# A change to a kernel

A Trainium2 kernel in raw Bass. Each change is traced through the code before it is run; then its result is given, and at the end why.

## The inputs

From the reference program:

~~~python
D_MODEL = 1024
BATCH = 1
SEQ = 2048
DEPTH = 1
D_MIX = D_MODEL
HG_HEADS = 4
HG_DK = 128
HG_DV = 128
HG_WIDTH = HG_HEADS * HG_DV
HG_CHUNK = 64
AT_HEADS = 8
AT_HEAD_DIM = 64
AT_WIDTH = AT_HEADS * AT_HEAD_DIM
DILATED_PATTERNS = ((128, 1), (512, 4), (2048, 16))
ATT_BLOCK = 128
ROPE_THETA = 10000.0
NORM_EPS = 1e-6
IN_SPLITS = (HG_HEADS * HG_DK, HG_HEADS * HG_DK, HG_WIDTH, HG_WIDTH,
             AT_WIDTH, AT_WIDTH, AT_WIDTH, AT_WIDTH)
IN_COLS = sum(IN_SPLITS)
kernel_name = "hgrn2_dilated_attn_parallel_hybrid"
_drawn_inputs = setup_inputs
def setup_inputs(seed: int = 0) -> dict:
    key = jax.random.key(seed)
    ks = jax.random.split(key, 8)
    x = jax.random.normal(ks[0], (BATCH, SEQ, D_MODEL), jnp.float32)
    norm_w = 1.0 + 0.02 * jax.random.normal(ks[1], (DEPTH, D_MODEL), jnp.float32)
    w_in = jax.random.normal(ks[2], (DEPTH, D_MODEL, IN_COLS), jnp.float32) * D_MODEL ** -0.5
    hgrn_lb_logits = 0.5 * jax.random.normal(ks[3], (DEPTH + 1, HG_HEADS * HG_DK), jnp.float32)
    hg_norm_w = 1.0 + 0.02 * jax.random.normal(ks[4], (DEPTH, HG_HEADS * HG_DV), jnp.float32)
    w_out = jax.random.normal(ks[5], (DEPTH, D_MIX, D_MODEL), jnp.float32) * D_MIX ** -0.5
    final_norm_w = 1.0 + 0.02 * jax.random.normal(ks[6], (D_MODEL,), jnp.float32)
    return {"x": x, "norm_w": norm_w, "w_in": w_in, "hgrn_lb_logits": hgrn_lb_logits,
            "hg_norm_w": hg_norm_w, "w_out": w_out, "final_norm_w": final_norm_w}
def setup_inputs(seed=0):
    import zlib
    import numpy as np
    out = dict(_drawn_inputs(seed))
    spreads = {}
    factors = {'norm_w': 4.613, 'hgrn_lb_logits': 2.71, 'hg_norm_w': 7.514, 'final_norm_w': 2.738}
    for name, (base, spread) in spreads.items():
        noise = np.random.default_rng([zlib.crc32(name.encode()), seed]).standard_normal(out[name].shape)
        drawn = base * np.exp(spread * noise) if base else spread * noise
        out[name] = __import__('jax').numpy.asarray(drawn.astype(out[name].dtype))
    for name, factor in factors.items():
        out[name] = (out[name] * factor).astype(out[name].dtype)
    return out
~~~

## The kernel

This version passes the check below. Parts that the changes do not touch are left out, as marked.

~~~python
import itertools
from contextlib import ExitStack
import numpy as np
import concourse.bass as bass
from concourse import mybir
F32 = mybir.dt.float32
F32R = mybir.dt.float32r
I32 = mybir.dt.int32
ALU = mybir.AluOpType
ACT = mybir.ActivationFunctionType
P = 128
SEQ, D = 2048, 1024
KT_N = D // P
TILES = SEQ // P
HG_UNITS, AT_UNITS = 4, 4
DENSE = HG_UNITS
AT_BLOCKS = AT_UNITS * 4
AT_TILES = AT_UNITS * 16
HG_PIECES = 4 * (2 * HG_UNITS + 3)
# ... lines 20 to 23 left out
NEAR_SLOTS = 3
FAR_SLOTS = 6
AT_SLOTS = 3
MX_SLOTS = 4
BLOCKS = 4
BT = SEQ // BLOCKS
CH = BT // P
HD = 64
# ... lines 32 to 34 left out
MASKED = -1e30
# ... lines 36 to 47 left out
    return sum(k == kind for k, _ in HG_STEPS[:HG_STEPS.index(("T", tile))])
# ... lines 49 to 55 left out
def filler_bank(kind, n):
    if n == 0 and kind != "Z":
        return 0 if kind == "A" else 7
    index = 3 * n + {"A": -1, "B": 0, "Z": 4}[kind]
    return 7 if index % 2 else 0
def far_slot(tile, kk):
    n = tile // CH
    full, g = n // BLOCKS, n % BLOCKS
    return full * CH * 10 + CH * (g * (g + 1) // 2) + (tile % CH) * (g + 1) + kk
def far_runs(tile):
    runs, kk, many = [], 0, tile // CH % BLOCKS + 1
# ... lines 67 to 73 left out
def build(nc, x, w_groups, w_units, w_out, norm_w, gate_g, lb_logits, final_w, rope, near_mask, far_mask, tri_masks, out):
    vg_dram = nc.dram_tensor("values_gates", (HG_UNITS, SEQ, GC), F32, kind="Internal").ap()
# ... lines 76 to 81 stand in the diff
        def at(name, start, shape, dt=F32):
            return nc.alloc_sbuf_tensor_at(name, [P] + list(shape), dt, offset=BASE + 4 * start)
        def sem(name):
            return ctx.enter_context(nc.semaphore(name))
        bank = [ctx.enter_context(nc.psum_tensor(f"bank{i}", [P, 512], F32)) for i in range(8)]
        U_HI, U_LO, W_AT, STAGE, IDENT, SG, VG, ROOM_AT, NW = 0, 16384, 32768, 40960, 41984, 42112, 42368, 42880, 57040
# ... lines 88 to 93 left out
        ident = at("ident", IDENT, [P])
# ... lines 95 to 101 left out
            def take(self, *shape):
                n = int(np.prod(shape))
                a = room[:, self.at:self.at + n]
                self.at += n
                assert self.at <= ROOM, self.at
                if len(shape) == 2:
                    a = a.rearrange("p (a b) -> p a b", a=shape[0])
                elif len(shape) == 3:
                    a = a.rearrange("p (a b c) -> p a b c", a=shape[0], b=shape[1])
                return a
# ... lines 112 to 130 left out
        p.at = r.at - 2 * CH * GC - 2 * CH
        xt = [p.take(D) for _ in range(2)]
        p2 = Room()
        p2.at = (3 * P + 2 * HG_UNITS + 2 + 3 * HG_UNITS + 16 + (HG_UNITS + 1) * P + P)
# ... lines 135 to 141 left out
        pT = [at(f"pT{s}", W_AT + 2048 + 512 * s, [4, P]) for s in range(3)]
        p_near = at("p_near", W_AT + 2048 + 1536, [2, 2 * P])
        near_m = at("near_m", SG, [2 * P])
        o_nf = at("o_nf", VG, [2, BT])
        spot = [VG + 2 * BT]
        def take(name, shape, dt=F32):
            where = spot[0]
            spot[0] += int(np.prod(shape))
            assert spot[0] <= NW, spot[0]
            return at(name, where, shape, dt), where
        ks = [take(f"ks{h}", [SEQ], F32R)[0] for h in range(2)]
        qd = [take(f"qd{s}", [2, BT], F32R)[0] for s in range(Q_SLOTS)]
        t1, t1_at = take("t1", [BT])
        r1, _ = take("r1", [BT])
# ... lines 156 to 162 stand in the diff
        far_m, _ = take("far_m", [BT])
        gate, _ = take("gate", [BT])
        st_near = [take(f"st_near{s}", [CH, 4])[0] for s in range(2)]
# ... lines 166 to 171 stand in the diff
        spot2 = [U_LO]
        def late(name, shape, dt=F32):
# ... lines 174 to 191 left out
        lo_done, vz_ready, sig_done = sem("lo_done"), sem("vz_ready"), sem("sig_done")
# ... lines 193 to 203 left out
        a_ready, b_ready, z_ready = sem("a_ready"), sem("b_ready"), sem("z_ready")
        a_read, b_read, th_done = sem("a_read"), sem("b_read"), sem("th_done")
        z_done, roped, qk_hi = sem("z_done"), sem("roped"), sem("qk_hi")
        qk_lo, ks_landed, tab_landed = sem("qk_lo"), sem("ks_landed"), sem("tab_landed")
        qd_landed = [sem(f"qd_landed{h}") for h in range(2)]
        mask_landed, s_ready, s_taken = sem("mask_landed"), sem("s_ready"), sem("s_taken")
        e_done, pt_mm, pt_near_far1 = sem("e_done"), sem("pt_mm"), sem("pt_near_far1")
        pt_far0, pv_mm, o_read = sem("pt_far0"), sem("pv_mm"), sem("o_read")
        nv_landed = [sem(f"nv_landed{s}") for s in range(NEAR_SLOTS)]
        fv_landed = [sem(f"fv_landed{s}") for s in range(2)]
# ... lines 214 to 220 stand in the diff
        mlo_done, y_ready, hsum_done = sem("mlo_done"), sem("y_ready"), sem("hsum_done")
        hsq_done, frs_done, fin_done = sem("hsq_done"), sem("frs_done"), sem("fin_done")
# ... lines 223 to 225 left out
        at_landed = [sem(f"at_landed{i}") for i in range(AT_SLOTS)]
# ... lines 227 to 233 left out
        def fillers(tile, first, many):
            at_ = AHEAD + 6 * tile + first
            return fill[at_:at_ + many]
        def dst_of(piece):
# ... lines 238 to 241 left out
            if piece < HG_PIECES + 2:
                kind, half = 2, piece - HG_PIECES
            else:
                kind, half = divmod((piece - HG_PIECES - 2) % 6, 2)
            st_ = stage[piece % 2][:, :, :].rearrange("p a b -> p (a b)").rearrange("p (k c) -> p k c", k=4)
            rows = slice(4 * half, 4 * half + 4)
            if kind == 2:
# ... lines 249 to 257 stand in the diff
        def vz_bank(t, beside):
            return {"prologue": (bank[7], bank[0]), "hgrn": (bank[7], bank[4]), "dense": (bank[1], bank[2])}[beside][t % 2]
        def unit_pieces(v):
            first = HG_PIECES + 2 + 6 * (v - 1)
            return range(first, first + 6)
# ... lines 263 to 265 left out
        def _(sp):
            def after(semaphore, value):
                sp.wait_ge(semaphore, value)
                if not isinstance(value, int):
                    sp.sem_inc(passed_sp, 1)
# ... lines 271 to 341 left out
            def load_mixed(t):
                sp.dma_start(mx[t % MX_SLOTS][:, :], mixed_dram[t * P:(t + 1) * P, :]).then_inc(mx_landed[t % MX_SLOTS], 16)
            def load_residual(t):
                sp.dma_start(xr[t % MX_SLOTS][:, :], x[t * P:(t + 1) * P, :]).then_inc(xr_landed[t % MX_SLOTS], 16)
            def load_attended(t):
                sp.dma_start(at_in[t % AT_SLOTS][:, :, :],
# ... lines 348 to 354 stand in the diff
                sp.dma_start(tab[:, :, :], rope[n % BLOCKS]).then_inc(tab_landed, 16)
            def load_unit_piece(piece):
                v, rest = (0, 4 + piece - HG_PIECES) if piece < HG_PIECES + 2 else divmod(piece - HG_PIECES + 4, 6)
                after(lo_done, piece - 1)
                sp.dma_start(stage[piece % 2][:, :, :].rearrange("p a b -> p (a b)"), w_units[v, rest]).then_inc(w_landed[piece % 2], 16)
# ... lines 360 to 371 left out
            def gather_queries(n, h):
                for z in range(2):
                    src = turned[z][32 * h:32 * h + 32, :, :].bitcast(F32).rearrange("p a b -> p (a b)")
                    sp.dma_start(qd[(2 * n + h) % Q_SLOTS][64 * z:64 * z + 64, :, :].bitcast(F32).rearrange("p a b -> p (a b)"),
                                 src[:, None, :].to_broadcast([32, 2, 2 * BT])).then_inc(qd_landed[h], 16)
# ... lines 377 to 383 left out
            for t in range(TILES):
                phase1_store(DENSE + 1, t, True)
                if t == 4:
# ... lines 387 to 389 left out
                    gather_queries(0, 1)
                    load_table(1)
            for z in range(2):
                after(vg_stored[z], (DENSE + 1) * 128)
# ... lines 394 to 416 stand in the diff
                    if T == 2 * TILES - 2:
                        for z in range(2):
# ... lines 419 to 434 stand in the diff
                                 st_far[n % 2][:, :, :].rearrange("p a b -> p (a b)")).then_inc(stat_stored, 16)
                if T == AT_TILES - 2:
                    after(z_ready, AT_BLOCKS)
                    sp.dma_start(fw[:, :], final_w).then_inc(fw_landed, 16)
                    for t in range(MX_SLOTS):
                        load_mixed(t)
                        load_residual(t)
# ... lines 442 to 453 stand in the diff
                load_attended(t)
                if t >= MX_SLOTS:
                    after(mT_mm, t + 1 - MX_SLOTS)
                    load_mixed(t)
                    after(hsum_done, t + 1 - MX_SLOTS)
                    load_residual(t)
# ... lines 460 to 465 stand in the diff
            after(fin_stored[0], TILES // 2 * 16)
            after(fin_stored[1], TILES // 2 * 16)
        @block.tensor
        def _(pe):
# ... lines 470 to 563 left out
            def filler_matmuls(kind, n, part):
                v, b = divmod(n, BLOCKS)
                bk = bank[filler_bank(kind, n)]
# ... lines 567 to 597 left out
            def filler(kind, n, part):
                for _ in filler_matmuls(kind, n, part):
                    pass
# ... lines 601 to 618 left out
            def scores(T, beside):
# ... lines 620 to 636 left out
                for h in range(2):
# ... lines 638 to 640 left out
                    for z in range(2):
                        last = nc.tensor.matmul(bank[2 + h][:, 0:P * (g + 1)], q[h][:, z, j::CH], keys, start=(z == 0), stop=(z == 1))
                        if z == 1:
                            last.then_inc(s_ready, 1)
                        next(beside, None)
                for _ in beside:
                    pass
            def turn_near_far0(T):
                g = T // CH % BLOCKS
# ... lines 650 to 657 stand in the diff
                                                   p_near[:, h, kk * P:(kk + 1) * P], ident[:, :])
                last.then_inc(pt_mm, 1)
# ... lines 660 to 666 stand in the diff
            def turn_far1(T):
                g = T // CH % BLOCKS
                pe.wait_ge(e_done, 4 * T + 4)
                pe.wait_ge(pt_near_far1, 2 * T + 1)
                for kk in range(g + 1):
                    last = nc.tensor.transpose(bank[4][:, kk * P:(kk + 1) * P], p_far[:, 1, kk * P:(kk + 1) * P], ident[:, :])
                last.then_inc(pt_mm, 1)
# ... lines 674 to 680 stand in the diff
                    pe.wait_ge(nv_landed[s % NEAR_SLOTS], 16 * (s // NEAR_SLOTS + 1))
# ... lines 682 to 688 stand in the diff
                pe.wait_ge(pt_near_far1, 2 * T + 2)
# ... lines 690 to 720 stand in the diff
                for f in fillers(T, 4, 2):
                    filler(*f)
# ... lines 723 to 734 left out
            pe.wait_ge(s_taken, 4 * AT_TILES)
            pe.wait_ge(o_read, AT_TILES)
            pe.wait_ge(z_done, AT_BLOCKS)
            pe.wait_ge(b_read, AT_BLOCKS)
            mixed_transposes(0)
# ... lines 740 to 747 stand in the diff
                for n in range(2):
# ... lines 749 to 756 left out
        def _(act):
# ... lines 758 to 760 left out
            def split_unit_hi(piece):
                hi, _, raw = dst_of(piece)
# ... lines 763 to 831 left out
                hg_unit(u)
# ... lines 833 to 838 stand in the diff
            for i in range(4):
# ... lines 840 to 847 left out
            def exps(T, far):
                n, j = divmod(T, CH)
                g = n % BLOCKS
                lo = P if T % TILES == 0 else 0
                for h in range(2):
                    act.wait_ge(s_taken, 4 * T + 2 * far + h + 1)
                    buf = p_far[:, h, 0:P * (g + 1)] if far else p_near[:, h, lo:]
                    stt = (st_far if far else st_near)[n % 2]
                    nc.scalar.activation(buf, buf, ACT.Exp, scale=-1.0, bias=stt[:, j, h:h + 1],
                                         accum_out=stt[:, j, 2 + h:3 + h]).then_inc(e_done, 1)
            def take_near(T):
# ... lines 859 to 863 left out
                else:
                    nc.scalar.copy(pT[0][:, :, :].rearrange("p a b -> p (a b)"), bank[4][:, :]).then_inc(pt_near_far1, 1)
            def take_far1(T):
                g = T // CH % BLOCKS
                act.wait_ge(pt_mm, 3 * T + 3)
                act.wait_ge(pv_mm, T)
                nc.scalar.copy(pT[2][:, 0:g + 1, :].rearrange("p a b -> p (a b)"), bank[4][:, 0:P * (g + 1)]).then_inc(pt_near_far1, 1)
            def take_output(T):
                n, j = divmod(T, CH)
                act.wait_ge(pv_mm, T + 1)
# ... lines 874 to 881 stand in the diff
                nc.scalar.activation(eb[:, :, :], eb[:, :, :], ACT.Exp).then_inc(exp_comb, 1)
            def out_weights_hi(j):
                act.wait_ge(wo_landed[j], 16)
                rows = slice(2 * (j % 4), 2 * (j % 4) + 2)
                nc.scalar.copy(wo_hi[j // 4][:, rows, :], wo_raw[j // 4][:, rows, :]).then_inc(wo_hi_done, 1)
            for T in range(AT_TILES + 1):
                n, i = divmod(T, CH)
# ... lines 889 to 936 stand in the diff
                        act.wait_ge(y_ready, t - 1)
                    nc.scalar.copy(mT_hi[t % 2][:, 4:8, :], at_in[t % AT_SLOTS][:, :, :])
                    act.wait_ge(mT_mm, t + 1)
                    nc.scalar.copy(mT_hi[t % 2][:, 0:4, :].rearrange("p a b -> p (a b)"), bank[1 + t % 2][:, :]).then_inc(mhi_done, 1)
# ... lines 941 to 946 left out
        def _(pool):
# ... lines 948 to 952 left out
            def split_unit_lo(piece):
                hi, lo, raw = dst_of(piece)
                pool.wait_ge(hi_done, piece + 1)
                nc.gpsimd.tensor_tensor(lo, raw, hi.bitcast(F32), ALU.subtract).then_inc(lo_done, 1)
# ... lines 957 to 1021 left out
                hg_unit(u)
# ... lines 1023 to 1038 stand in the diff
                nc.gpsimd.tensor_tensor(wo_lo[j // 4][:, rows, :], wo_raw[j // 4][:, rows, :], wo_hi[j // 4][:, rows, :].bitcast(F32),
                                        ALU.subtract).then_inc(wo_lo_pool, 1)
# ... lines 1041 to 1055 stand in the diff
                pool.wait_ge(hsq_done, t + 1)
                nc.gpsimd.tensor_scalar(ms_f[:, t:t + 1], ms_f[:, t:t + 1], 1.0 / D, EPS, ALU.mult, ALU.add).then_inc(pool_step, 1)
# ... lines 1058 to 1063 stand in the diff
            def tick(ins):
                count[0] += 1
                ins.then_inc(dve_step, 1)
                return count[0]
            def settle(upto=None):
                dve.wait_ge(dve_step, upto or count[0])
# ... lines 1070 to 1073 left out
            def tt(dst, a_, b_, op=ALU.mult):
                return nc.vector.tensor_tensor(dst, a_, b_, op)
# ... lines 1076 to 1127 left out
            def hg_unit(u):
                for kind, b in HG_STEPS:
# ... lines 1130 to 1200 left out
                    elif kind == "M":
# ... lines 1202 to 1204 left out
                        for l in range(LEVELS):
# ... lines 1206 to 1210 left out
                            half = bank[2 + l % 2][:, 0:BT // 2].rearrange("p (c t) -> p c t", c=CH)
# ... lines 1212 to 1249 left out
            def classes(ap):
                return ap.rearrange("p (m c) -> p c m", c=CH)
            def rope_a(n):
                dve.wait_ge(a_ready, n + 1)
                dve.wait_ge(tab_landed, 16 * (n + 1))
                if n >= 1:
                    dve.wait_ge(ks_landed, 64 * n)
                    dve.wait_ge(qd_landed[0], 32 * n)
                    dve.wait_ge(qd_landed[1], 32 * n)
                bk = bank[filler_bank("A", n)][:, :]
                settle()
# ... lines 1261 to 1280 stand in the diff
                tt(turned[1][:, 1, :], t3[:, :], turned[1][:, 0, :].bitcast(F32), ALU.subtract).then_inc(qk_lo, 1)
            def lows(T, far):
# ... lines 1283 to 1296 left out
            def take_far0(T):
                g = T // CH % BLOCKS
                dve.wait_ge(pt_mm, 3 * T + 2)
                dve.wait_ge(pv_mm, T)
                nc.vector.tensor_copy(pT[1][:, 0:g + 1, :].rearrange("p a b -> p (a b)"), bank[5][:, 0:P * (g + 1)]).then_inc(pt_far0, 1)
            def differences(n):
# ... lines 1303 to 1309 stand in the diff
                tick(tt(ea[:, :, :], top[:, :, :], near[:, :, 0:2], ALU.subtract))
                tt(eb[:, :, :], top[:, :, :], far[:, :, 0:2], ALU.subtract).then_inc(diff_done, 1)
            def mix_weights(n):
                near, far = st_near[n % 2], st_farn[n % 2]
                dve.wait_ge(exp_comb, n + 1)
                tick(tt(den[:, :, :], ea[:, :, :], near[:, :, 2:4]))
                tick(tt(tsum[:, :, :], eb[:, :, :], far[:, :, 2:4]))
                settle()
                tick(tt(den[:, :, :], den[:, :, :], tsum[:, :, :], ALU.add))
# ... lines 1319 to 1342 stand in the diff
            for T in range(AT_TILES):
                n, i = divmod(T, CH)
# ... lines 1345 to 1352 stand in the diff
                                                   op0=ALU.add, op1=ALU.mult).then_inc(z_done, 1)
# ... lines 1354 to 1380 stand in the diff
                    tt(mT_lo[t % 2][:, 4:8, :], at_in[t % AT_SLOTS][:, :, :], mT_hi[t % 2][:, 4:8, :].bitcast(F32), ALU.subtract)
                    tt(mT_lo[t % 2][:, 0:4, :].rearrange("p a b -> p (a b)"), bank[1 + t % 2][:, :],
                       mT_hi[t % 2][:, 0:4, :].rearrange("p a b -> p (a b)").bitcast(F32), ALU.subtract).then_inc(mlo_done, 1)
                if t >= 1 and t - 1 < TILES:
# ... lines 1385 to 1389 left out
                    for q in range(2):
# ... lines 1391 to 1398 stand in the diff
                    if z == 0:
                        dve.wait_ge(fw_landed, 16)
                    nc.vector.scalar_tensor_tensor(out=hh[z % 2][:, :], in0=hh[z % 2][:, :], scalar=rs_f[:, z:z + 1], in1=fw[:, :],
                                                   op0=ALU.mult, op1=ALU.mult).then_inc(fin_done, 1)
def constants():
    half = HD // 2
# ... lines 1405 to 1414 left out
    far = np.where(times > 0, -np.log(np.maximum(times, 1)), -MASKED).astype(np.float32)
# ... lines 1416 to 1422 left out
def kernel(x, norm_w, w_in, hgrn_lb_logits, hg_norm_w, w_out, final_norm_w):
# ... lines 1424 to 1443 left out
    rope, near, far, tri = constants()
# ... lines 1445 to 1462 left out
~~~

## The check

Each version is built for the chip and then run in the instruction-level simulator with its race detector on. The run must end, and the outputs must be finite and agree with the reference within bounds. A version can fail by a data race, a semaphore race, a deadlock, NaN or inf, wrong values, a read of memory that it has not written, or a refusal by the build. The simulator fills memory that was never written with NaN and refuses most reads of bytes that still belong to an earlier tile.

## Change 1, to the kernel above

~~~diff
--- before.py
+++ after.py
@@ -76,6 +76,7 @@
     v_dram = nc.dram_tensor("values", (2, SEQ, GC), F32, kind="Internal").ap()
     mixed_dram = nc.dram_tensor("mixed", (SEQ, D // 2), F32, kind="Internal").ap()
     at_dram = nc.dram_tensor("attended", (D // 2, SEQ), F32, kind="Internal").ap()
+    wt_dram = nc.dram_tensor("mix_weights", (AT_BLOCKS, 2, 2, BT), F32, kind="Internal").ap()
     stat_dram = nc.dram_tensor("far_stats", (AT_BLOCKS, BT * 4), F32, kind="Internal").ap()
     with ExitStack() as ctx:
         BASE = 1152
@@ -156,7 +157,8 @@
         t2, t2_at = take("t2", [BT])
         t3, _ = take("t3", [BT])
         turned = [at("turned0", t1_at, [2, BT], F32R), at("turned1", t2_at, [2, BT], F32R)]
-        tab, _ = take("tab", [2, BT])
+        tab, tab_at = take("tab", [2, BT])
+        wide = at("wide", tab_at, [2, BT])
         far_v, _ = take("far_v", [FAR_SLOTS, P])
         near_v, _ = take("near_v", [NEAR_SLOTS, P])
         p_far, _ = take("p_far", [2, BT])
@@ -166,6 +168,7 @@
         st_far = [take(f"st_far{s}", [CH, 4])[0] for s in range(2)]
         st_farn = [take(f"st_farn{s}", [CH, 4])[0] for s in range(2)]
         top, ea, eb, den, tsum = (take(s, [CH, 2])[0] for s in ("top", "ea", "eb", "den", "tsum"))
+        w16, _ = take("w16", [2, 2, CH])
         wo_hi = [at(f"wo_hi{s}", U_HI + 4096 * s, [KT_N, 512], F32R) for s in range(2)]
         wo_lo = [at(f"wo_lo{s}", U_HI + 8192 + 4096 * s, [KT_N, 512], F32R) for s in range(2)]
         wo_raw = [at(f"wo_raw{s}", U_HI + 8192 + 4096 * s, [KT_N, 512]) for s in range(2)]
@@ -214,7 +217,8 @@
         stat_stored, stat_landed, diff_done = sem("stat_stored"), sem("stat_landed"), sem("diff_done")
         exp_comb, wts_ready, wt_mm = sem("exp_comb"), sem("wts_ready"), sem("wt_mm")
         wt_read, comb_added, comb_done = sem("wt_read"), sem("comb_added"), sem("comb_done")
-        comb_stored = sem("comb_stored")
+        comb_stored, wt_stored, wide_landed = sem("comb_stored"), sem("wt_stored"), sem("wide_landed")
+        weighed, sin_done, k_first, k_second = sem("weighed"), sem("sin_done"), sem("k_first"), sem("k_second")
         wo_landed = [sem(f"wo_landed{s}") for s in range(8)]
         wo_hi_done, wo_lo_pool, wo_lo_dve = sem("wo_hi_done"), sem("wo_lo_pool"), sem("wo_lo_dve")
         fw_landed, mT_mm, mhi_done = sem("fw_landed"), sem("mT_mm"), sem("mhi_done")
@@ -249,9 +253,9 @@
                 return z_hi[:, rows, :], z_lo[:, rows, :], st_
             cols = slice(P * kind, P * kind + P)
             return w_hi[1][:, rows, cols], w_lo[1][:, rows, cols], st_
-        def gather_keys(queue, n):
+        def gather_keys(queue, n, heads=(0, 1)):
             cols = slice((n % BLOCKS) * BT, (n % BLOCKS + 1) * BT)
-            for h in range(2):
+            for h in heads:
                 for z in range(2):
                     queue.dma_start(ks[h][64 * z:64 * z + 64, cols].bitcast(F32),
                                     turned[z][64 + 32 * h:96 + 32 * h, :, :].bitcast(F32)).then_inc(ks_landed, 16)
@@ -348,7 +352,7 @@
                              at_dram.rearrange("(k p) s -> p k s", k=4)[:, :, t * P:(t + 1) * P]).then_inc(at_landed[t % AT_SLOTS], 16)
             def store_output(n):
                 v, b = divmod(n, BLOCKS)
-                sp.dma_start(at_dram[v * P:(v + 1) * P, b * BT:(b + 1) * BT], gate[:, :]).then_inc(comb_stored, 16)
+                sp.dma_start(at_dram[v * P:(v + 1) * P, b * BT:(b + 1) * BT], wide[:, 0, :]).then_inc(comb_stored, 16)
             after(out_stored[0], HG_UNITS * 32 + ONE)
             after(out_stored[1], HG_UNITS * 32 + ONE)
             def load_table(n):
@@ -394,23 +398,60 @@
             load_near(0)
             load_near(1)
             load_far(0)
+            def load_far_stats(n):
+                after(stat_stored, 16 * (n + 1))
+                if n >= 2:
+                    after(wts_ready, n - 1)
+                sp.dma_start(st_farn[n % 2][:, :, :],
+                             stat_dram[n].rearrange("(c t w) -> t c w", c=CH, w=4)).then_inc(stat_landed, 16)
+            def store_weights(n):
+                after(wt_read, n + 1)
+                sp.dma_start(wt_dram[n].rearrange("f h (c t) -> (f h c) t", c=CH), wide[0:16, 0, 0:P]).then_inc(wt_stored, 16)
+            def widen_weights(n):
+                after(wt_stored, 16 * (n + 1))
+                for h in range(2):
+                    sp.dma_start(wide[HD * h:HD * h + HD, :, :], wt_dram[n, :, h, :][None, :, :].to_broadcast([HD, 2, BT]))\
+                        .then_inc(wide_landed, 16)
+            def load_out_weights(j):
+                rows = slice(2 * (j % 4), 2 * (j % 4) + 2)
+                sp.dma_start(wo_raw[j // 4][:, rows, :], w_out[j // 4, :, rows, :]).then_inc(wo_landed[j], 16)
             for T in range(AT_TILES):
                 n, i = divmod(T, CH)
                 v, g = divmod(n, BLOCKS)
-                if i == 3 and n + 1 < AT_BLOCKS:
-                    after(s_ready, 3 * T + 3)
-                    gather_queries(n + 1, 1)
                 if i == 0 and n >= 1:
-                    after(stat_stored, 16 * n)
-                    if n >= 3:
-                        after(wts_ready, n - 2)
-                    sp.dma_start(st_farn[(n - 1) % 2][:, :, :],
-                                 stat_dram[n - 1].rearrange("(c t w) -> t c w", c=CH, w=4)).then_inc(stat_landed, 16)
-                if i == 1 and n + 1 < AT_BLOCKS:
+                    load_far_stats(n - 1)
+                if i == 1 and n >= 1:
+                    store_weights(n - 1)
+                    widen_weights(n - 1)
+                if i == 2 and n + 1 < AT_BLOCKS:
                     after(qk_lo, n + 2)
                     if n >= 1:
                         after(s_ready, 12 * n)
                     gather_queries(n + 1, 0)
+                    if g != 3:
+                        gather_keys(sp, n + 1, (1,))
+                if i == 3 and n + 1 < AT_BLOCKS:
+                    after(s_ready, 3 * T + 2)
+                    gather_queries(n + 1, 1)
+                    if g == 3:
+                        after(s_ready, 3 * T + 3)
+                        gather_keys(sp, n + 1, (1,))
+                if i == 3 and n + 2 < AT_BLOCKS:
+                    after(b_read, n + 2)
+                    if n >= 1:
+                        after(comb_stored, 16 * n)
+                    load_table(n + 2)
+                if v + 1 < AT_UNITS and (g, i) in ((1, 2), (2, 0), (2, 3)):
+                    z = ((1, 2), (2, 0), (2, 3)).index((g, i))
+                    load_unit_piece(unit_pieces(v + 1)[2 * z])
+                    load_unit_piece(unit_pieces(v + 1)[2 * z + 1])
+                if n == AT_BLOCKS - 1 and i < 2:
+                    after(z_ready, AT_BLOCKS)
+                    for j in range(4 * i, 4 * i + 4):
+                        load_out_weights(j)
+                if i == 2 and n >= 1:
+                    after(comb_done, n)
+                    store_output(n - 1)
                 if T >= 1:
                     after(pv_mm, T)
                     load_far(T)
@@ -419,16 +460,6 @@
                             after(vg_stored[z], (DENSE + 2) * 128)
                     if T + 1 < AT_TILES:
                         load_near(T + 1)
-                if i == 1 and n + 2 < AT_BLOCKS:
-                    after(b_read, n + 2)
-                    load_table(n + 2)
-                if i == 2 and n >= 1:
-                    after(comb_done, n)
-                    store_output(n - 1)
-                if v + 1 < AT_UNITS and (g, i) in ((1, 2), (2, 1), (2, 3)):
-                    z = ((1, 2), (2, 1), (2, 3)).index((g, i))
-                    load_unit_piece(unit_pieces(v + 1)[2 * z])
-                    load_unit_piece(unit_pieces(v + 1)[2 * z + 1])
                 if i == 3:
                     after(e_done, 4 * T + 4)
                     sp.dma_start(stat_dram[n].rearrange("(i w) -> i w", i=P),
@@ -442,12 +473,7 @@
             after(comb_stored, 16 * (AT_BLOCKS - 3))
             for t in range(AT_SLOTS):
                 load_attended(t)
-            after(stat_stored, 16 * AT_BLOCKS)
-            after(wts_ready, AT_BLOCKS - 2)
-            sp.dma_start(st_farn[(AT_BLOCKS - 1) % 2][:, :, :],
-                         stat_dram[AT_BLOCKS - 1].rearrange("(c t w) -> t c w", c=CH, w=4)).then_inc(stat_landed, 16)
-            after(comb_done, AT_BLOCKS)
-            store_output(AT_BLOCKS - 1)
+            load_far_stats(AT_BLOCKS - 1)
             for t in range(AT_SLOTS, TILES):
                 after(comb_stored, 16 * (AT_BLOCKS - 3 + t // CH))
                 after(mlo_done, t + 1 - AT_SLOTS)
@@ -460,6 +486,12 @@
                     z = t - MX_SLOTS
                     after(fin_done, z + 1)
                     sp.dma_start(out[z * P:(z + 1) * P, :], hh[z % 2][:, :]).then_inc(fin_stored[z % 2], 16)
+                if t == AT_SLOTS + 2:
+                    store_weights(AT_BLOCKS - 1)
+                    widen_weights(AT_BLOCKS - 1)
+                if t == AT_SLOTS + 4:
+                    after(comb_done, AT_BLOCKS)
+                    store_output(AT_BLOCKS - 1)
             for t in range(TILES - MX_SLOTS, TILES):
                 after(fin_done, t + 1)
                 sp.dma_start(out[t * P:(t + 1) * P, :], hh[t % 2][:, :]).then_inc(fin_stored[t % 2], 16)
@@ -650,8 +682,6 @@
                 lo = 1 if T % TILES == 0 else 0
                 pe.wait_ge(e_done, 4 * T + 2)
                 pe.wait_ge(pt_near_far1, 2 * T)
-                if T >= CH:
-                    pe.wait_ge(wt_read, 2 * (T // CH) - 1)
                 for h in range(2):
                     for kk in range(lo, 2):
                         last = nc.tensor.transpose(bank[4][:, (2 * h + kk) * P:(2 * h + kk + 1) * P],
@@ -660,7 +690,7 @@
                 pe.wait_ge(e_done, 4 * T + 3)
                 pe.wait_ge(pt_far0, T)
                 if T >= CH:
-                    pe.wait_ge(wt_read, 2 * (T // CH))
+                    pe.wait_ge(wt_read, T // CH)
                 for kk in range(g + 1):
                     last = nc.tensor.transpose(bank[5][:, kk * P:(kk + 1) * P], p_far[:, 0, kk * P:(kk + 1) * P], ident[:, :])
                 last.then_inc(pt_mm, 1)
@@ -674,7 +704,9 @@
             def weigh(T):
                 g = T // CH % BLOCKS
                 lo = 1 if T % TILES == 0 else 0
-                pe.wait_ge(o_read, T)
+                if T >= 2:
+                    pe.wait_ge(o_read, T - 1)
+                near_o, far_o = 2 * P * (T % 2), 2 * P * (T % 2) + P
                 pe.wait_ge(pt_near_far1, 2 * T + 1)
                 for kk in range(lo, 2):
                     s = T - 1 + kk
@@ -682,7 +714,7 @@
                 for h in range(2):
                     hs = slice(HD * h, HD * h + HD)
                     for kk in range(lo, 2):
-                        nc.tensor.matmul(bank[6][hs, 0:P], near_v[:, (T - 1 + kk) % NEAR_SLOTS, hs], pT[0][:, 2 * h + kk, :],
+                        nc.tensor.matmul(bank[6][hs, near_o:near_o + P], near_v[:, (T - 1 + kk) % NEAR_SLOTS, hs], pT[0][:, 2 * h + kk, :],
                                          start=(kk == lo), stop=(kk == 1))
                 pe.wait_ge(fv_landed[T % 2], 16 * far_loads(T))
                 pe.wait_ge(pt_far0, T + 1)
@@ -690,31 +722,21 @@
                 for h in range(2):
                     hs = slice(HD * h, HD * h + HD)
                     for kk in range(g + 1):
-                        last = nc.tensor.matmul(bank[6][hs, P:2 * P], far_v[:, far_slot(T, kk) % FAR_SLOTS, hs], pT[1 + h][:, kk, :],
+                        last = nc.tensor.matmul(bank[6][hs, far_o:far_o + P], far_v[:, far_slot(T, kk) % FAR_SLOTS, hs], pT[1 + h][:, kk, :],
                                                 start=(kk == 0), stop=(kk == g))
                 last.then_inc(pv_mm, 1)
-            def spread_weights(n):
+            def turn_weights(n):
                 pe.wait_ge(wts_ready, n + 1)
-                for f, w in enumerate((ea, eb)):
-                    if f == 0:
-                        pe.wait_ge(pt_near_far1, 8 * (n + 1))
-                    else:
-                        pe.wait_ge(pt_far0, 4 * (n + 1))
-                    for j in range(CH):
-                        for h in range(2):
-                            last = nc.tensor.matmul(bank[4 + f][HD * h:HD * h + HD, j * P:(j + 1) * P],
-                                                    w[:, j, h:h + 1].to_broadcast([P, HD]), ident[:, :], start=True, stop=True)
-                    last.then_inc(wt_mm, 1)
+                pe.wait_ge(pt_far0, 4 * (n + 1))
+                nc.tensor.matmul(bank[5][0:16, 0:P], w16[:, :, :, :].rearrange("p f h c -> p (f h c)"), ident[:, :],
+                                 start=True, stop=True).then_inc(wt_mm, 1)
             for T in range(AT_TILES):
                 scores(T, itertools.chain.from_iterable(filler_matmuls(*f) for f in fillers(T, 0, 2)))
-                mixes = T % CH == 1 and T > CH
-                if mixes:
-                    spread_weights(T // CH - 1)
-                    for f in fillers(T, 2, 1):
-                        filler(*f)
+                if T % CH == 1 and T > CH:
+                    turn_weights(T // CH - 1)
                 if T >= 1:
                     turn_near_far0(T - 1)
-                for f in fillers(T, 3, 1) if mixes else fillers(T, 2, 2):
+                for f in fillers(T, 2, 2):
                     filler(*f)
                 if T >= 1:
                     turn_far1(T - 1)
@@ -740,8 +762,8 @@
             for t in range(TILES):
                 if t + 1 < TILES:
                     mixed_transposes(t + 1)
-                if t == 1:
-                    spread_weights(AT_BLOCKS - 1)
+                if t == 2:
+                    turn_weights(AT_BLOCKS - 1)
                 pe.wait_ge(mlo_done, t + 1)
                 if t >= 2:
                     pe.wait_ge(hsum_done, t - 1)
@@ -833,6 +855,7 @@
             hg_unit(HG_UNITS - 1)
             def queries_keys_hi(n):
                 act.wait_ge(roped, n + 1)
+                act.wait_ge(k_second, n + 1)
                 nc.scalar.copy(turned[0][:, 0, :], r1[:, :])
                 nc.scalar.copy(turned[1][:, 0, :], t3[:, :]).then_inc(qk_hi, 1)
             act.wait_ge(vz_ready, (DENSE + 1) * 16)
@@ -874,8 +897,9 @@
                 if T == 0:
                     act.wait_ge(vg_stored[0], (DENSE + 2) * 128)
                     act.wait_ge(vg_stored[1], (DENSE + 2) * 128)
-                act.wait_ge(comb_done, n)
-                nc.scalar.copy(o_nf[:, :, j * P:(j + 1) * P], bank[6][:, 0:2 * P].rearrange("p (f t) -> p f t", f=2)).then_inc(o_read, 1)
+                act.wait_ge(weighed, 2 * n)
+                half = 2 * P * (T % 2)
+                nc.scalar.copy(o_nf[:, :, j * P:(j + 1) * P], bank[6][:, half:half + 2 * P].rearrange("p (f t) -> p f t", f=2)).then_inc(o_read, 1)
             def exp_differences(n):
                 act.wait_ge(diff_done, n + 1)
                 nc.scalar.activation(ea[:, :, :], ea[:, :, :], ACT.Exp)
@@ -889,48 +913,44 @@
                 v, g = divmod(n, BLOCKS)
                 if T >= 1:
                     take_near(T - 1)
+                if T < AT_TILES:
+                    exps(T, 0)
+                if T >= 1:
+                    take_far1(T - 1)
+                if T < AT_TILES:
+                    exps(T, 1)
+                if i == 0 and 1 <= n < AT_BLOCKS:
+                    exp_differences(n - 1)
                 if i == 1 and n + 1 < AT_BLOCKS:
                     queries_keys_hi(n + 1)
-                if T < AT_TILES:
-                    exps(T, 0)
+                if i == 2:
+                    act.wait_ge(z_ready, n + 1)
+                    if n >= 1:
+                        act.wait_ge(comb_done, n)
+                    nc.scalar.activation(gate[:, :], bank[filler_bank("Z", n)][:, :], ACT.Tanh, scale=0.5).then_inc(th_done, 1)
+                for z in {0: (T - 1,), 1: (), 2: (T - 2, T - 1), 3: (T - 1,)}[i]:
+                    if z >= 0:
+                        take_output(z)
+                if i == 2 and g != 3:
+                    act.wait_ge(qk_lo, n + 2)
+                    gather_keys(nc.scalar, n + 1, (0,))
                 if i == 3 and g == 3 and n + 1 < AT_BLOCKS:
                     act.wait_ge(s_ready, 3 * T + 3)
                     act.wait_ge(qk_lo, n + 2)
-                    gather_keys(nc.scalar, n + 1)
-                if T >= 1:
-                    take_far1(T - 1)
-                if i == 0 and 1 <= n < AT_BLOCKS:
-                    exp_differences(n - 1)
-                if T < AT_TILES:
-                    exps(T, 1)
-                if T >= 1:
-                    take_output(T - 1)
-                if i == 1 and g != 3 and n + 1 < AT_BLOCKS:
-                    act.wait_ge(qk_lo, n + 2)
-                    gather_keys(nc.scalar, n + 1)
-                if i == 2:
-                    act.wait_ge(z_ready, n + 1)
-                    if n >= 1:
-                        act.wait_ge(comb_stored, 16 * n)
-                    nc.scalar.activation(gate[:, :], bank[filler_bank("Z", n)][:, :], ACT.Tanh, scale=0.5).then_inc(th_done, 1)
-                if v + 1 < AT_UNITS and (g, i) in ((2, 0), (2, 2), (3, 2)):
-                    z = ((2, 0), (2, 2), (3, 2)).index((g, i))
+                    gather_keys(nc.scalar, n + 1, (0,))
+                if v + 1 < AT_UNITS and (g, i) in ((1, 3), (2, 0), (3, 2)):
+                    z = ((1, 3), (2, 0), (3, 2)).index((g, i))
                     if z < 2:
                         act.wait_ge((a_ready, b_ready)[z], 4 * v + 4)
                     else:
                         act.wait_ge(z_ready, 4 * v + 4)
                     split_unit_hi(unit_pieces(v + 1)[2 * z])
                     split_unit_hi(unit_pieces(v + 1)[2 * z + 1])
-                if T == AT_TILES - 4:
-                    act.wait_ge(z_ready, AT_BLOCKS)
-                    for j in range(8):
-                        rows = slice(2 * (j % 4), 2 * (j % 4) + 2)
-                        nc.scalar.dma_start(wo_raw[j // 4][:, rows, :], w_out[j // 4, :, rows, :]).then_inc(wo_landed[j], 16)
                 for j in {AT_TILES - 3: (0,), AT_TILES - 2: (1, 2), AT_TILES - 1: (3, 4), AT_TILES: (5, 6, 7)}.get(T, ()):
                     out_weights_hi(j)
-                if T == AT_TILES:
+            for t in range(TILES + 2):
+                if t == 1:
                     exp_differences(AT_BLOCKS - 1)
-            for t in range(TILES + 2):
                 if t < TILES:
                     act.wait_ge(at_landed[t % AT_SLOTS], 16 * (t // AT_SLOTS + 1))
                     if t >= 2:
@@ -1023,16 +1043,37 @@
             hg_unit(HG_UNITS - 1)
             for i in range(4):
                 split_lo(2 * DENSE + 2, i, 0)
+            def classes(ap):
+                return ap.rearrange("p (m c) -> p c m", c=CH)
+            def keys_first(n, pieces):
+                pool.wait_ge(lo_done, pieces)
+                if n >= 2:
+                    pool.wait_ge(comb_done, n - 1)
+                pool.wait_ge(sin_done, n + 1)
+                nc.gpsimd.tensor_tensor(r1[64:128, :].rearrange("p (c m) -> p c m", c=CH), classes(t1[64:128, :]), classes(t3[64:128, :]),
+                                        ALU.subtract).then_inc(k_first, 1)
+            def keys_second(n):
+                pool.wait_ge(b_read, n + 1)
+                pool.wait_ge(k_first, n + 1)
+                nc.gpsimd.tensor_tensor(t3[64:128, :].rearrange("p (c m) -> p c m", c=CH), classes(t1[64:128, :]), classes(t2[64:128, :]),
+                                        ALU.add).then_inc(k_second, 1)
+                pool.wait_ge(k_second, n + 1)
+            def combine(n):
+                pool.wait_ge(wide_landed, 32 * (n + 1))
+                pool.wait_ge(o_read, 4 * (n + 1))
+                nc.gpsimd.tensor_tensor(wide[:, 0, :], wide[:, 0, :], o_nf[:, 0, :], ALU.mult).then_inc(weighed, 1)
+                far = wide[:, 1, :].rearrange("p (m c) -> p m c", c=CH)
+                nc.gpsimd.tensor_tensor(far, far, o_nf[:, 1, :].rearrange("p (c m) -> p m c", c=CH), ALU.mult).then_inc(weighed, 1)
+                pool.wait_ge(weighed, 2 * n + 2)
+                nc.gpsimd.tensor_tensor(wide[:, 0, :], wide[:, 0, :], wide[:, 1, :], ALU.add).then_inc(comb_added, 1)
+                pool.wait_ge(z_done, n + 1)
+                pool.wait_ge(comb_added, n + 1)
+                nc.gpsimd.tensor_tensor(wide[:, 0, :], wide[:, 0, :], gate[:, :], ALU.mult).then_inc(comb_done, 1)
+            keys_first(0, HG_PIECES)
+            keys_second(0)
             split_unit_lo(HG_PIECES)
             split_unit_lo(HG_PIECES + 1)
-            def combine(n):
-                pool.wait_ge(wt_read, 2 * n + 2)
-                nc.gpsimd.tensor_tensor(o_nf[:, 0, :].rearrange("p (m c) -> p m c", c=CH),
-                                        o_nf[:, 0, :].rearrange("p (m c) -> p m c", c=CH),
-                                        o_nf[:, 1, :].rearrange("p (c m) -> p m c", c=CH), ALU.add).then_inc(comb_added, 1)
-                pool.wait_ge(z_done, n + 1)
-                pool.wait_ge(comb_added, n + 1)
-                nc.gpsimd.tensor_tensor(gate[:, :], gate[:, :], o_nf[:, 0, :], ALU.mult).then_inc(comb_done, 1)
+            split = HG_PIECES + 2
             def out_weights_lo(j):
                 pool.wait_ge(wo_hi_done, j + 1)
                 rows = slice(2 * (j % 4), 2 * (j % 4) + 2)
@@ -1041,15 +1082,21 @@
             for T in range(AT_TILES + 1):
                 n, i = divmod(T, CH)
                 v, g = divmod(n, BLOCKS)
+                if v + 1 < AT_UNITS and (g, i) in ((2, 0), (2, 1), (3, 3)):
+                    z = ((2, 0), (2, 1), (3, 3)).index((g, i))
+                    if z == 1:
+                        keys_second(n + 1)
+                    split_unit_lo(unit_pieces(v + 1)[2 * z])
+                    split_unit_lo(unit_pieces(v + 1)[2 * z + 1])
+                    split += 2
+                if i == 0 and n + 1 < AT_BLOCKS:
+                    keys_first(n + 1, split)
+                if i == 1 and n + 1 < AT_BLOCKS and not (v + 1 < AT_UNITS and g == 2):
+                    keys_second(n + 1)
                 if i == 1 and n >= 1:
                     combine(n - 1)
-                if v + 1 < AT_UNITS and (g, i) in ((2, 0), (2, 2), (3, 2)):
-                    z = ((2, 0), (2, 2), (3, 2)).index((g, i))
-                    split_unit_lo(unit_pieces(v + 1)[2 * z])
-                    split_unit_lo(unit_pieces(v + 1)[2 * z + 1])
                 for j in {AT_TILES - 2: (0,), AT_TILES - 1: (2,), AT_TILES: (4, 6)}.get(T, ()):
                     out_weights_lo(j)
-            combine(AT_BLOCKS - 1)
             nc.gpsimd.memset(o_half[:, :], -0.5).then_inc(pool_step, 1)
             own += 1
             for t in range(TILES):
@@ -1058,6 +1105,8 @@
                 own += 1
                 pool.wait_ge(pool_step, own)
                 nc.gpsimd.tensor_tensor(rs_f[:, t:t + 1], ms_f[:, t:t + 1], o_half[:, :], ALU.pow).then_inc(frs_done, 1)
+                if t == 2:
+                    combine(AT_BLOCKS - 1)
         @block.vector
         def _(dve):
             count = [0]
@@ -1261,20 +1310,20 @@
                 tick(tt(t1[:, :], bk, tab[:, 0, :]))
                 last = tt(t2[:, :], bk, tab[:, 1, :])
                 last.then_inc(a_read, 1)
-            def rope_b(n):
+            def rope_first(n):
                 dve.wait_ge(b_ready, n + 1)
                 dve.wait_ge(a_read, n + 1)
                 bk = bank[filler_bank("B", n)][:, :]
-                tick(tt(t3[:, :], bk, tab[:, 1, :]))
-                settle()
+                tt(t3[:, :], bk, tab[:, 1, :]).then_inc(sin_done, 1)
+                dve.wait_ge(sin_done, n + 1)
                 tick(tt(r1[0:64, :], t1[0:64, :], t3[0:64, :], ALU.subtract))
-                tick(tt(r1[64:128, :].rearrange("p (c m) -> p c m", c=CH), classes(t1[64:128, :]), classes(t3[64:128, :]), ALU.subtract))
+            def rope_second(n):
+                bk = bank[filler_bank("B", n)][:, :]
+                dve.wait_ge(k_first, n + 1)
                 settle()
                 tt(t1[:, :], bk, tab[:, 0, :]).then_inc(b_read, 1)
                 dve.wait_ge(b_read, n + 1)
-                tick(tt(t3[0:64, :], t1[0:64, :], t2[0:64, :], ALU.add))
-                tt(t3[64:128, :].rearrange("p (c m) -> p c m", c=CH), classes(t1[64:128, :]), classes(t2[64:128, :]), ALU.add)\
-                    .then_inc(roped, 1)
+                tt(t3[0:64, :], t1[0:64, :], t2[0:64, :], ALU.add).then_inc(roped, 1)
             def queries_keys_lo(n):
                 dve.wait_ge(qk_hi, n + 1)
                 tt(turned[0][:, 1, :], r1[:, :], turned[0][:, 0, :].bitcast(F32), ALU.subtract)
@@ -1303,7 +1352,7 @@
                 near, far = st_near[n % 2], st_farn[n % 2]
                 dve.wait_ge(stat_landed, 16 * (n + 1))
                 if n >= 1:
-                    dve.wait_ge(wt_mm, 2 * n)
+                    dve.wait_ge(wt_mm, n)
                 settle()
                 tick(tt(top[:, :, :], near[:, :, 0:2], far[:, :, 0:2], ALU.min))
                 settle()
@@ -1319,24 +1368,23 @@
                 settle()
                 tick(nc.vector.reciprocal(den[:, :, :], den[:, :, :]))
                 settle()
-                for w in (ea, eb):
-                    last = nc.vector.scalar_tensor_tensor(out=w[:, :, :], in0=w[:, :, :], scalar=0.5, in1=den[:, :, :],
-                                                          op0=ALU.mult, op1=ALU.mult)
+                for f, w in enumerate((ea, eb)):
+                    last = nc.vector.scalar_tensor_tensor(out=w16[:, f, :, :].rearrange("p h c -> p c h"), in0=w[:, :, :], scalar=0.5,
+                                                          in1=den[:, :, :], op0=ALU.mult, op1=ALU.mult)
                 last.then_inc(wts_ready, 1)
-            def weigh_outputs(n):
-                dve.wait_ge(o_read, 4 * (n + 1))
-                dve.wait_ge(wt_mm, 2 * n + 1)
-                tt(o_nf[:, 0, :], o_nf[:, 0, :], bank[4][:, :]).then_inc(wt_read, 1)
-                dve.wait_ge(wt_mm, 2 * n + 2)
-                far = o_nf[:, 1, :].rearrange("p (c m) -> p m c", c=CH)
-                tt(far, far, bank[5][:, :].rearrange("p (m c) -> p m c", c=CH)).then_inc(wt_read, 1)
+            def take_weights(n):
+                dve.wait_ge(wt_mm, n + 1)
+                if n >= 1:
+                    dve.wait_ge(comb_stored, 16 * n)
+                nc.vector.tensor_copy(wide[0:16, 0, 0:P], bank[5][0:16, 0:P]).then_inc(wt_read, 1)
             def out_weights_lo(j):
                 dve.wait_ge(wo_hi_done, j + 1)
                 rows = slice(2 * (j % 4), 2 * (j % 4) + 2)
                 tt(wo_lo[j // 4][:, rows, :], wo_raw[j // 4][:, rows, :], wo_hi[j // 4][:, rows, :].bitcast(F32), ALU.subtract)\
                     .then_inc(wo_lo_dve, 1)
             rope_a(0)
-            rope_b(0)
+            rope_first(0)
+            rope_second(0)
             queries_keys_lo(0)
             dve.wait_ge(mask_landed, 32)
             dve.wait_ge(vz_ready, (DENSE + 2) * 16)
@@ -1345,8 +1393,14 @@
                 v, g = divmod(n, BLOCKS)
                 if i == 0:
                     restart()
+                if i == 0 and n + 1 < AT_BLOCKS:
+                    rope_a(n + 1)
+                if i == 1 and n + 1 < AT_BLOCKS:
+                    rope_second(n + 1)
                 if i == 1 and n >= 1:
-                    weigh_outputs(n - 1)
+                    take_weights(n - 1)
+                if i == 2 and n + 1 < AT_BLOCKS:
+                    queries_keys_lo(n + 1)
                 if i == 3:
                     dve.wait_ge(th_done, n + 1)
                     nc.vector.scalar_tensor_tensor(out=gate[:, :], in0=gate[:, :], scalar=1.0, in1=bank[filler_bank("Z", n)][:, :],
@@ -1354,27 +1408,21 @@
                 if i == 0 and n >= 2:
                     dve.wait_ge(stat_stored, 16 * (n - 1))
                 lows(T, 0)
-                if i == 1 and n + 1 < AT_BLOCKS:
-                    queries_keys_lo(n + 1)
                 if T >= 1:
                     take_far0(T - 1)
-                if i == 0 and n + 1 < AT_BLOCKS:
-                    rope_a(n + 1)
+                lows(T, 1)
                 if i == 0 and n >= 1:
                     differences(n - 1)
-                lows(T, 1)
+                if i == 0 and n + 1 < AT_BLOCKS:
+                    rope_first(n + 1)
                 if i == 0 and n >= 1:
                     mix_weights(n - 1)
-                if i == 0 and n + 1 < AT_BLOCKS:
-                    rope_b(n + 1)
                 if T == AT_TILES - 1:
                     out_weights_lo(1)
                     out_weights_lo(3)
             take_far0(AT_TILES - 1)
             out_weights_lo(5)
             out_weights_lo(7)
-            differences(AT_BLOCKS - 1)
-            mix_weights(AT_BLOCKS - 1)
             for t in range(TILES + 2):
                 if t < TILES:
                     dve.wait_ge(mhi_done, t + 1)
@@ -1391,8 +1439,12 @@
                         yb = ((bank[3], bank[6]), (bank[7], bank[0]))[z % 2][q]
                         last = tt(hh[z % 2][:, 512 * q:512 * q + 512], yb[:, :], xr[z % MX_SLOTS][:, 512 * q:512 * q + 512], ALU.add)
                     last.then_inc(hsum_done, 1)
+                if t == 0:
+                    differences(AT_BLOCKS - 1)
                 if t == 1:
-                    weigh_outputs(AT_BLOCKS - 1)
+                    mix_weights(AT_BLOCKS - 1)
+                if t == 2:
+                    take_weights(AT_BLOCKS - 1)
                 if t >= 2:
                     z = t - 2
                     dve.wait_ge(frs_done, z + 1)
~~~

### Trace

1. Hunks in order.
- DRAM `wt_dram` (16,2,2,512) is added.
- `wide` [2,512] is laid over `tab`; `w16` [2,2,4] is added.
- New semaphores: `wt_stored`, `wide_landed`, `weighed`, `sin_done`, `k_first`, `k_second`.
- `gather_keys` takes a heads argument; the output store reads `wide[:, 0, :]`, not `gate`.
- SP loop: stats, weight store and widening, gathers, `load_table`, unit pieces and output weights are rearranged; the tail too.
- PE: `turn_weights` replaces `spread_weights` (bank 5, 16 rows); `weigh` alternates halves of bank 6.
- ACT: order of exps, tanh, outputs and gathers; `take_output` waits on `weighed`.
- Pool: `keys_first`, `keys_second`, new `combine`, moved splits.
- DVE: rope cut into `rope_a`, `rope_first`, `rope_second`; `take_weights`; `w16` written by `mix_weights`.

2. Space. The takes from VG+1024 = 43392: `ks` 4096, `t1,r1,t2,t3` 2048, `tab` 1024, `far_v` 768, `near_v` 384, `p_far` 1024, `far_m` 512, `gate` 512, statistics 96, five small ones 40, `w16` 16. That is 53912 without `qd`. Three query slots give 56984, below NW = 57040, 56 floats spare. Four slots would already have broken the old assert, so the addition fits.

3. `wide` over `tab`. Does any table read overlap a weight write? In block n, DVE reads `tab` in `rope_a(n+1)`, `rope_first` and `rope_second`, the last closing with `dve.wait_ge(b_read, n + 1)` (argument n+1). `take_weights(n-1)` follows on DVE. The next table load waits `after(comb_stored, 16 * n)`, which is the store of `wide` for block n-1. The overlay is ordered.

4. `take_weights`, store, widen. `wide[0:16, 0, 0:P]` is written, `wt_read` counts n, `store_weights` waits `wt_read`, `widen_weights` waits `wt_stored` 16n, and `combine(n-1)` waits `wide_landed` 32n. Row order is (f h c) on both sides: `w16` flattened "f h c" and `wt_dram` rearranged "(f h c) t". The data agree.

5. Query slot. `gather_queries(n+1, 1)` writes slot (2n+3)%3, the slot of block n head 0. It now waits `s_ready` 3T+2 at T = 4n+3. Three increments per tile, the last two being far h=0 and far h=1 in the printed loop, leave the near one first; count 3T+2 is then far h=0 finished. The near lines are left out.

6. Bank 6. `weigh(T)` waits only `o_read` ≥ T-1, so half T%2 is free, but is the other half being read by ACT in the same bank? `take_output(4n)` now sits in ACT's iteration 4n+2, after `take_far1(4n+1)`. PE's `weigh(4n+1)` far matmuls start on that copy's `pt_near_far1`. ACT needs only `pv_mm` ≥ 4n+1, which is met earlier. Nothing orders the ACT read of columns 0:256 against the PE write of columns 256:512, same quadrants. The Trainium skill's PSUM page says that two engines in one bank and quadrant collide even on disjoint columns. The other offsets are ordered: `weigh(4n+2)` needs `take_near(4n+2)` in ACT's next iteration. This is a possible conflict, first reachable at T = 2 (ACT reading output 0 while PE weighs tile 1).

7. Rope split, block 0 and 1. Pool before its loop: `keys_first(0, HG_PIECES)` has n = 0, so no `comb_done` wait; `sin_done` 1 comes from DVE's `rope_first(0)`; `k_first` = 1 lets `rope_second(0)` write `t1`; `b_read` 1 lets `keys_second(0)` run. ACT's `queries_keys_hi` waits both `roped` and `k_second`, so `t1`, `t2` are not overwritten while Pool reads them. Closed for n = 0.

8. Pool loop by hand.
- T=0 (n=0, i=0): `keys_first(1, split)`; 1 is below 2, so no `comb_done` wait. `k_first` becomes 2.
- T=1: `keys_second(1)`; `if i == 1 and n >= 1: combine(n - 1)` does not fire, n being 0.
- T=2, T=3: no calls; (g,i) = (0,2) and (0,3) are not split positions.
- T=4 (n=1, i=0): `keys_first(2, split)`. Inside, `if n >= 2:` holds, so `pool.wait_ge(comb_done, n - 1)` is a wait for `comb_done` ≥ 1.

Who raises `comb_done` to 1? The only printed increment is the last line of `combine`. `combine(0)` is called at T=5 (n=1, i=1), later on the same Pool stream. At T=4 the count is 0.

9. Could the wait be passed otherwise? The calls of `combine` are `combine(n - 1)` at i=1 and `combine(AT_BLOCKS - 1)` in the tail, both on Pool and both after T=4. `comb_done` is an old name with its one increment moved inside the new `combine`. Does Pool overtake a blocked wait? The code is raw, each engine has its own program counter, and the Trainium skill's ScalarE/VectorE/GpSimdE queue statement is strict FIFO. The wait stands ahead of the instruction that satisfies it. In general `keys_first(m)` runs in block m-1, where only combines up to m-3 have been issued, a count of m-2, while it asks for m-1. The count is one too high on every schedule.

10. What stops then. `k_first` stays at 2, so DVE's `rope_second(2)` at T=5 blocks on `k_first` ≥ 3. `take_weights(0)`, `lows(5, ...)` and `take_far0(4)` lie behind it. PE's `turn_near_far0(4)` waits `wt_read` ≥ 1, ACT's exps of tile 5 wait `s_taken`, and SP's `store_weights(0)` waits `wt_read` ≥ 1. All five engines wait.

11. Remaining places, briefly. ACT's split at (1,3) waits `a_ready` 4v+4; Pool's matching low splits follow at (2,0), and SP's reload of the stage slots waits `lo_done`, so no second cycle shows there. `gate` is rewritten after `comb_done` ≥ n, and `o_nf` after `weighed` ≥ 2n; both read sides are Pool's `combine`. Pool operands are all SBUF. The filler order and AHEAD are left out, and the first fault does not depend on them.

12. Weighing. The bank 6 overlap of step 6 may be met at T=2, yet it depends on whether ACT's read and PE's write are judged at bank granularity or actually coincide. The Pool self-wait at T=4 is certain on every schedule: `keys_first(2)` waits for a count that only a later Pool instruction can give. The forecast is that the run does not end.

Verdict before the run: it deadlocks (chance of passing: 3 in 100).

### Result

The version failed with a data race.

~~~text
PsumBankConflict: PSUM bank conflict (core 0): Activation READ(bank6) and the earlier PE WRITE(bank6) both use PSUM bank 6, partitions 0-31, and nothing orders them: the earlier instruction is PE instruction #3957 and engine Activation is only synchronized with PE instructions through #3946.
Prior Instruction I-4363 :  PE Matmult wait:S[pt_near_far1]>=4 out=[dt.float32@bank6_set+384:[[512, 64], [1, 128]]] in=[dt.float32@pT1_67_set:[[512, 128], [1, 128]], dt.float32@far_v_85_set+128:[[768, 128], [1, 64]]] start_tensor_calc=True stop_tensor_calc=True tile_size=(128, 64) tile_position=(0, 0) 
Current Instruction I-9803 : ACT TensorCopy wait:S[weighed]>=0 out=[dt.float32@o_nf_71_set:[[1024, 128], [512, 2], [1, 128]]] in=[dt.float32@bank6_set:[[512, 128], [1, 256]]]  update:S[o_read]++1
~~~

## Trying a fix

Step 6 found this: `bank6_set+384`, waiting `pt_near_far1` 4, is tile 1's far output; I-9803 reads tile 0's columns 0:256. ACT's read must wait for that tile's `pv_mm`. Steps 8 and 9 name the second fault: `keys_first(m)` may wait only for `comb_done` m-2.

~~~diff
--- before.py
+++ after.py
@@ -894,5 +894,5 @@
             def take_output(T):
                 n, j = divmod(T, CH)
-                act.wait_ge(pv_mm, T + 1)
+                act.wait_ge(pv_mm, T + 2 if j == 0 else T + 1)
                 if T == 0:
                     act.wait_ge(vg_stored[0], (DENSE + 2) * 128)
@@ -1048,6 +1048,6 @@
             def keys_first(n, pieces):
                 pool.wait_ge(lo_done, pieces)
-                if n >= 2:
-                    pool.wait_ge(comb_done, n - 1)
+                if n >= 3:
+                    pool.wait_ge(comb_done, n - 2)
                 pool.wait_ge(sin_done, n + 1)
                 nc.gpsimd.tensor_tensor(r1[64:128, :].rearrange("p (c m) -> p c m", c=CH), classes(t1[64:128, :]), classes(t3[64:128, :]),
~~~

`take_output(4n)` now waits for `pv_mm` 4n+2, which `take_output(4n+1)`, next in the same ACT iteration, needed anyway, and `weigh(4n+1)`, which gives that count, asks at most 4n of `o_read`, so no cycle is added. `weigh(4n+2)` still follows `take_near(4n+2)`, after both reads. `keys_first(3)` asks for count 1, given by `combine(0)`, and every issued combine is still drained. The main risk is a fault beyond T=2 that the early stop hid, such as filler timing or the moved tail in left-out lines. Chance of passing: 73 in 100.

The patched version passed the check.

The run confirms that the two hunks together pass; neither was tested alone, and the patched version was not run on a chip. The patch cures both faults. It gives up only a possible overlap of ACT's read of output 4n with `weigh(4n+1)`. The cause's "must wait" is too strong: PE's `weigh(4n+1)` waiting for that read would also order the pair. Whether that wait could run is not shown: the read stands behind ACT's wait for `z_ready` n+1, and the filler order is left out. The printed code shows no further place to mend.

## Why change 1 failed

The rule is in the message, and the Trainium skill's PSUM page states it too: two engines in one bank and quadrant collide even on disjoint columns. Before the change, `pe.wait_ge(o_read, T)` ordered each `weigh(T)` after the previous read.

Pool's rule is separate: a wait cannot count an increment that only a later instruction of its own queue gives.

A chip would be exposed to the conflict too: by that page an overlap raises `PSUM_COLLISION` and readers mostly get wrong data. Whether the two overlap in time there was not run.

The trace in hindsight. Step 6 traced the exact pair and the missing order. The false step was 12, which ranked it behind the hang because it "depends on whether ACT's read and PE's write are judged at bank granularity or actually coincide". Step 6 had already cited the PSUM page's bank-and-quadrant rule. The race detector needs only a missing order, not a coincidence in time, and its report comes at ACT's iteration 2.

The Pool self-wait of steps 8 and 9 holds on recount, but it holds up the other engines only from `rope_second(2)` at T = 5, and the hang itself was not run. In the patched version `keys_first(3)`, at T = 8, is the first to ask for a count of 1, after `combine(0)` was issued at T = 5.

To carry over. When a PSUM output is double-buffered as two halves of one bank and the wait is loosened by one tile, check every offset for an order between the reader of one half and the writer of the other where both use the same 32-partition quadrant, since the bank and quadrant together are the unit. Rank an unordered pair by its place in the loop against a later deadlock, not by whether it seems to overlap in time.
